# Two-layer trunk mixing delta rule, differential attention, convolution and memory attention

A Trainium2 kernel in Tile, and a series of changes to it. Each change is traced through the code, then its result is given.

`run_jobs` streams each job's weights in four quarters from HBM, splits them into F32R `hi` and `lo` parts, and multiplies them with activation slices split the same way, accumulating in a two-slot PSUM pool `pp`. Between quarters `tick` advances Python generator tasks, which emit the evacuation, normalisation, attention, scan and store work on TensorE and the other engines. Most working tiles come from one tag `t` with `NSLOT` slots of 774 floats per partition, and activation halves come from the tags `h0` and `h1` with 16 slots each. Code is emitted under `tc.manual_schedule()`, Tile derives the semaphores from reads and writes, and `ready`, `until` and the `st` dictionaries decide when a job or a task may emit its next instructions.

## The inputs

The reference program's inputs, by name, type and shape:

~~~text
x_prompt: float32 [1, 256, 2048]
x_sample: float32 [1, 512, 2048]
mem_prompt: float32 [1, 256, 2048]
mem_sample: float32 [1, 256, 2048]
norm_pre: float32 [2, 2048]
norm_post: float32 [2, 2048]
norm_mem: float32 [2, 2048]
w_in: float32 [2, 2048, 7184]
gdn_conv: float32 [2, 5, 1536]
gdn_A_log: float32 [2, 2, 4]
gdn_dt_bias: float32 [2, 2, 4]
gdn_norm: float32 [2, 128]
diff_lambda: float32 [2, 4, 64]
diff_norm: float32 [2, 128]
conv_w: float32 [2, 3, 512]
w_mem_kv: float32 [2, 2048, 1024]
w_out: float32 [2, 2048, 2048]
~~~

## The kernel

This version passes the check below. Parts that the changes do not touch are left out, as marked.

~~~python
import math
from contextlib import ExitStack
import numpy as np
import concourse.bass as bass
import concourse.tile as tile
from concourse import mybir
F32 = mybir.dt.float32
F32R = mybir.dt.float32r
I32 = mybir.dt.int32
AF = mybir.ActivationFunctionType
ALU = mybir.AluOpType
AX = mybir.AxisListType
PSUM = bass.MemoryType.PSUM
DRAM = bass.MemoryType.DRAM
P = 128
D = 2048
KT = D // P
NS, NP = 512, 256
T = NS + NP
NCH = T // P
DEPTH = 2
NMEM = 256
EPS = 1e-6
GROUPS = ((0, NS, 0, 4), (NS, NP, 4, 2))
COL = dict(aq=0, ak=512, av=1024, az=1552, bq=2064, bk=2576, bv=3088, bz=3600,
           cb=4112, cc=4624, cx=5136, cz=5648, mq=6160, mz=6672)
DECO, BETO = 1536, 1544
PARTS = dict(A=("ak", "aq", "av", "az"), B=("bq", "bk", "bv", "bz"), C=("cc", "cx", "cb", "cz"), M=("mq", "mz"))
def unit_order():
    u = [(p, h) for h in range(3) for g in "ABCM" for p in PARTS[g]]
    return u + [(p, 3) for p in PARTS["A"] + PARTS["B"] + ("cc", "cx", "mq", "mz", "cb", "cz")]
UNITS = unit_order()
UIDX = {u: i for i, u in enumerate(UNITS)}
NU = len(UNITS)
YORD = [0, 4, 8, 12, 1, 5, 9, 13, 2, 6, 10, 14, 3, 7, 15, 11]
NSLOT = 24
TICK = 0.6
class Job:
    def __init__(self, src, segs, out, done=None, ready=None, wscale=None, start=None):
        self.src, self.segs, self.out, self.done, self.ready = src, segs, out, done, ready
        self.wscale, self.start = wscale, start
        self.w = [None] * 4
class Task:
    def __init__(self, gen):
        self.gen, self.need, self.wait = gen, 0, 0
class Trunk:
    def __init__(self, ctx, tc, io):
        self.ctx, self.tc, self.nc, self.io = ctx, tc, tc.nc, io
        self.uid = 0
        self.cst = ctx.enter_context(tc.tile_pool(name="cst", bufs=1))
        self.hp = ctx.enter_context(tc.tile_pool(name="hp", bufs=KT))
        self.wp = ctx.enter_context(tc.tile_pool(name="wp", bufs=3))
        self.sm = ctx.enter_context(tc.tile_pool(name="sm", bufs=2))
        self.pp = ctx.enter_context(tc.tile_pool(name="pp", bufs=2, space=PSUM))
        self.ps = ctx.enter_context(tc.tile_pool(name="ps", bufs=4, space=PSUM))
        self.dr = ctx.enter_context(tc.tile_pool(name="dr", bufs=2, space=DRAM))
        self.tasks = []
        self.jobs = []
    def nm(self, s):
        self.uid += 1
        return f"{s}_{self.uid}"
    def small(self, m, tag, bufs=None):
        return self.sm.tile([P, m], F32, tag=tag, name=self.nm(tag), bufs=bufs)
    def psl(self):
        return self.ps.tile([P, 512], F32, tag="s", name=self.nm("s"))
    def ppt(self):
        return self.pp.tile([P, 1024], F32, tag="pp", name=self.nm("pp"))
    def sc(self, name="t"):
        return self.wk.tile([P, 774], F32, tag="t", name=self.nm(name), bufs=NSLOT)
    def sc3(self, name="t"):
        return self.sc(name)[:, :T].rearrange("p (n c) -> p n c", n=NCH)
    def hslot(self, g):
        return self.hp.tile([P, 2, GROUPS[g][1]], F32R, tag=f"h{g}", name=self.nm(f"h{g}"))
    def spawn(self, gen, front=False):
        t = Task(gen)
        if front:
            self.tasks.insert(0, t)
        else:
            self.tasks.append(t)
    def tick(self):
        room = 4
        for t in list(self.tasks):
            if t.wait > 0:
                t.wait -= 1
                continue
            if t.need > room:
                continue
            room -= t.need
            try:
                r = next(t.gen)
            except StopIteration:
                self.tasks.remove(t)
                continue
            t.need, t.wait = r if isinstance(r, tuple) else (r or 0, 0)
    def until(self, cond):
        n = 0
        while not cond():
            self.tick()
            n += 1
            assert n < 2000, "a task waits for something that never comes"
    def wload(self, i):
        if i < len(self.quarters):
            job, q = self.quarters[i]
            rf = self.wp.tile([P, 4, P], F32, tag="raw", name=self.nm("raw"))
            self.nc.sync.dma_start(rf, job.src[:, 4 * q:4 * q + 4, :])
            job.w[q] = rf
    def wsplit(self, i):
        if i >= len(self.quarters):
            return
        nc = self.nc
        job, q = self.quarters[i]
        rf = job.w[q]
        hi = self.wp.tile([P, 4, P], F32R, tag="hi", name=self.nm("hi"))
        lo = self.wp.tile([P, 4, P], F32R, tag="lo", name=self.nm("lo"))
        if job.wscale is None:
            nc.scalar.copy(hi, rf)
            nc.vector.tensor_tensor(lo, rf, hi.bitcast(F32), ALU.subtract)
        else:
            for j in range(4):
                w = job.wscale[:, 4 * q + j:4 * q + j + 1]
                nc.scalar.activation(hi[:, j, :], rf[:, j, :], AF.Copy, scale=w)
                nc.vector.scalar_tensor_tensor(lo[:, j, :], rf[:, j, :], w, hi[:, j, :].bitcast(F32),
                                               ALU.mult, ALU.subtract)
        job.w[q] = (hi, lo)
    def run_jobs(self):
        nc = self.nc
        self.quarters = [(job, q) for job in self.jobs for q in range(4)]
        for i in range(3):
            self.wload(i)
        for i in range(2):
            self.wsplit(i)
        work = 1.0
        for i, (job, q) in enumerate(self.quarters):
            if q == 0 and job.start is not None:
                job.start()
            if work >= TICK or q == 0:
                self.tick()
                work = 0.0
            work += sum(GROUPS[g][1] for g in job.segs) / T
            self.wload(i + 3)
            self.wsplit(i + 2)
            if job.ready is not None:
                self.until(lambda: job.ready(q))
            if q == 0:
                job.ps = job.out()
            hi, lo = job.w[q]
            for j in range(4):
                k = 4 * q + j
                for w, x in ((hi, 0), (hi, 1), (lo, 0)):
                    for g in job.segs:
                        o, n = GROUPS[g][:2]
                        nc.tensor.matmul(job.ps[:, o:o + n], w[:, j, :], job.H[g][k][:, x, :],
                                         start=(k == 0 and w is hi and x == 0), stop=(k == KT - 1 and w is lo))
            if q == 3 and job.done is not None:
                job.done(job.ps)
        self.until(lambda: not self.tasks)
    def job(self, src, segs, out, H, **kw):
        j = Job(src, segs, out, **kw)
        j.H = H
        self.jobs.append(j)
        return j
    def load_consts(self):
        nc, io, cst = self.nc, self.io, self.cst
        def ld(name, shape, src):
            t = cst.tile(shape, F32, name=name)
            nc.gpsimd.dma_start(t, src)
            return t
        self.nmem = cst.tile([P, DEPTH, KT], F32, name="nmem_s")
        nc.scalar.dma_start(self.nmem, io["nmem"])
        m = ld("masks_s", [P, 6, P], io["masks"])
        self.ident, self.LE, self.GT, self.GE, self.LT, self.ones = (m[:, i, :] for i in range(6))
        self.npre = ld("npre_s", [P, DEPTH, KT], io["npre"])
        self.npost = ld("npost_s", [P, DEPTH, KT], io["npost"])
        self.ropeC = ld("ropeC", [P, NS], io["rope_c"])
        self.ropeS = ld("ropeS", [P, NS], io["rope_s"])
        self.gconv = ld("gconv_s", [P, DEPTH, 12, 5], io["gconv"])
        self.cconv = ld("cconv_s", [P, DEPTH, 4, 3], io["cconv"])
        self.gn = ld("gnorm_s", [P, DEPTH], io["gnorm"])
        self.dn = ld("dnorm_s", [P, DEPTH], io["dnorm"])
        self.dtb = ld("dtb_s", [P, DEPTH, 8], io["dtb"].partition_broadcast(P))
        self.alog = ld("alog_s", [P, DEPTH, 8], io["alog"].partition_broadcast(P))
    def params(self):
        nc, cst = self.nc, self.cst
        lpt, prt = self.sc("lp"), self.sc("lpr")
        lp = lpt[:, 0:512].rearrange("p (l a c) -> p l a c", l=DEPTH, a=4)
        pr = prt[:, 0:256].rearrange("p (l a c) -> p l a c", l=DEPTH, a=2)
        nc.gpsimd.dma_start(lp, self.io["dlam"].partition_broadcast(P))
        self.gnw = cst.tile([P, DEPTH], F32, name="gnw")
        nc.vector.tensor_scalar(self.gnw, self.gn, 0.5, None, ALU.mult)
        self.dnw = cst.tile([P, DEPTH], F32, name="dnw")
        self.nA = cst.tile([P, DEPTH, 8], F32, name="nA")
        nc.scalar.activation(self.nA, self.alog, AF.Exp)
        nc.vector.tensor_scalar(self.nA, self.nA, -1.0, None, ALU.mult)
        self.nlam = cst.tile([P, DEPTH], F32, name="nlam")
        sm = cst.tile([P, DEPTH, 2], F32, name="lamsm")
        for l in range(DEPTH):
            li = 0.8 - 0.6 * math.exp(-0.3 * l)
            nc.vector.tensor_scalar(self.dnw[:, l:l + 1], self.dn[:, l:l + 1], 0.5 * (1.0 - li), None, ALU.mult)
            for j in range(2):
                nc.vector.tensor_tensor(pr[:, l, j, :], lp[:, l, 2 * j, :], lp[:, l, 2 * j + 1, :], ALU.mult)
        nc.vector.tensor_reduce(sm, pr, AX.X, ALU.add)
        nc.scalar.activation(sm, sm, AF.Exp)
        for l in range(DEPTH):
            li = 0.8 - 0.6 * math.exp(-0.3 * l)
            nc.vector.tensor_tensor(self.nlam[:, l:l + 1], sm[:, l, 1:2], sm[:, l, 0:1], ALU.subtract)
            nc.vector.tensor_scalar(self.nlam[:, l:l + 1], self.nlam[:, l:l + 1], -li, None, ALU.add)
    def rsqrt(self, s, m, tag="rs"):
        nc = self.nc
        y = self.small(m, tag + "y")
        t = self.small(m, tag + "t")
        nc.vector.tensor_scalar(y.bitcast(I32), s.bitcast(I32), 1, None, ALU.logical_shift_right)
        nc.vector.tensor_scalar(y.bitcast(I32), y.bitcast(I32), -1, 0x5F3759DF, ALU.mult, ALU.add)
        for _ in range(3):
            nc.vector.tensor_tensor(t, y, y, ALU.mult)
            nc.vector.scalar_tensor_tensor(t, t, -0.5, s, ALU.mult, ALU.mult)
            nc.vector.scalar_tensor_tensor(y, t, 1.5, y, ALU.add, ALU.mult)
        return y
    def rstd_rows(self, acc, off, width, out):
        nc = self.nc
        nch = width // P
        yield 1
        ps = self.psl()
        for n in range(nch):
            nc.tensor.matmul(ps[:, n:n + 1], acc[:, off + n * P:off + (n + 1) * P], self.ones[:, 0:1])
        s = self.small(nch, "nbs")
        nc.vector.tensor_scalar(s, ps[:, :nch], 1.0 / D, EPS, ALU.mult, ALU.add)
        y = self.rsqrt(s, nch, "nb")
        dgt = self.sc("dg")
        dg = dgt[:, :width].rearrange("p (n c) -> p n c", n=nch)
        nc.vector.tensor_tensor(dg, self.ident.unsqueeze(1).to_broadcast([P, nch, P]),
                                y.unsqueeze(2).to_broadcast([P, nch, P]), ALU.mult)
        yield 2
        for o in range(0, width, 512):
            w = min(512, width - o)
            pb = self.psl()
            nc.tensor.matmul(pb[:, :w], self.ones, dgt[:, o:o + w])
            nc.scalar.copy(out[:, off + o:off + o + w], pb[:, :w])
    def split(self, slot, t):
        nc = self.nc
        nc.scalar.copy(slot[:, 0, :], t)
        nc.vector.tensor_tensor(slot[:, 1, :], t, slot[:, 0, :].bitcast(F32), ALU.subtract)
    def memory_jobs(self):
        nc, io = self.nc, self.io
        W = 2 * NMEM
        self.kTd = [self.dr.tile([P, 4, W], F32, tag=f"kTd{l}", name=f"kTd{l}", bufs=1) for l in range(DEPTH)]
        self.vd = [self.dr.tile([P, 4, 512], F32, tag=f"vd{l}", name=f"vd{l}", bufs=1) for l in range(DEPTH)]
        H = [[], None]
        self.mem_rb, self.kv_done = None, 0
        def load():
            acc = self.sc("macc")
            mt = []
            for k in range(KT):
                t = self.sc("mem")[:, :W]
                nc.sync.dma_start(t, io["memT"][k * P:(k + 1) * P, :])
                mt.append(t)
            for q in range(4):
                for k in range(4 * q, 4 * q + 4):
                    s = self.hslot(0)
                    H[0].append(s)
                    if k % 2:
                        nc.vector.tensor_copy(s[:, 0, :], mt[k])
                        nc.gpsimd.tensor_tensor(s[:, 1, :], mt[k], s[:, 0, :].bitcast(F32), ALU.subtract)
                    else:
                        self.split(s, mt[k])
                yield 0
            for k in range(KT):
                if k == 0:
                    nc.scalar.activation(acc[:, :W], mt[k], AF.Square)
                elif k % 2:
                    sq = self.sc("msq")[:, :W]
                    nc.gpsimd.tensor_tensor(sq, mt[k], mt[k], ALU.mult)
                    nc.vector.tensor_tensor(acc[:, :W], acc[:, :W], sq, ALU.add)
                else:
                    sq = self.sc("msq")[:, :W]
                    nc.scalar.activation(sq, mt[k], AF.Square)
                    nc.gpsimd.tensor_tensor(acc[:, :W], acc[:, :W], sq, ALU.add)
                if k % 8 == 7:
                    yield 0
            rb = self.sc("mrb")
            yield from self.rstd_rows(acc, 0, W, rb)
            self.mem_rb = rb
            yield 0
            self.params()
        def evac(l, c):
            def done(ps):
                def go():
                    while self.mem_rb is None:
                        yield 0
                    t = self.sc("kv")
                    nc.vector.tensor_tensor(t[:, :W], ps[:, :W], self.mem_rb[:, :W], ALU.mult)
                    self.kv_done += 1
                    if c < 4:
                        yield 0
                        nc.sync.dma_start(self.kTd[l][:, c, :], t[:, :W])
                        return
                    yield 1
                    pt = self.psl()
                    for m in range(4):
                        nc.tensor.transpose(pt[:, m * P:(m + 1) * P], t[:, m * P:(m + 1) * P], self.ident)
                    t2 = self.sc("kv2")
                    nc.scalar.copy(t2[:, :W], pt)
                    yield 0
                    nc.sync.dma_start(self.vd[l][:, :, (c - 4) * P:(c - 3) * P],
                                      t2[:, :W].rearrange("p (m c) -> p m c", m=4))
                self.spawn(go(), front=True)
            return done
        self.spawn(load())
        for l in range(DEPTH):
            for c in range(8):
                last = l == DEPTH - 1 and c == 7
                self.job(io["wkv"][l, c], (0,), self.ppt, H, done=evac(l, c), wscale=self.nmem[:, l, :],
                         ready=lambda q, i=8 * l + c: len(H[0]) >= 4 * q + 4 and self.kv_done >= i - 1,
                         start=(lambda: self.spawn(self.first_sample())) if last else
                               ((lambda: self.spawn(self.first_x())) if l == 0 and c == 2 else None))
    def first_x(self):
        nc, io = self.nc, self.io
        acc = self.sc("xacc")
        xs = self.xs = []
        self.x_rb = None
        for k in range(KT):
            t = self.sc("x")[:, :T]
            nc.sync.dma_start(t, io["xT"][k * P:(k + 1) * P, :])
            xs.append(t)
            if k % 2:
                yield 0
        for k in range(KT):
            if k == 0:
                nc.scalar.activation(acc[:, :T], xs[k], AF.Square)
            else:
                sq = self.sc("xsq")[:, :T]
                nc.scalar.activation(sq, xs[k], AF.Square)
                nc.gpsimd.tensor_tensor(acc[:, :T], acc[:, :T], sq, ALU.add)
            yield 0
        rb = self.sc("xrb")
        yield from self.rstd_rows(acc, 0, T, rb)
        yield 0
        for k in range(KT):
            nc.vector.scalar_tensor_tensor(xs[k], xs[k], self.npre[:, 0, k:k + 1], rb[:, :T], ALU.mult, ALU.mult)
            s = self.hslot(1)
            self.split(s, xs[k][:, NS:T])
            self.Hl[0][1].append(s)
            yield 0
        self.x_rb = rb
    def first_sample(self):
        for q in range(4):
            yield 0
            while self.x_rb is None:
                yield 0
            for k in range(4 * q, 4 * q + 4):
                s = self.hslot(0)
                self.split(s, self.xs[k][:, 0:NS])
                self.Hl[0][0].append(s)
    def decay_weights(self, l):
        nc = self.nc
        rawt = self.sc("dbraw")
        raw = rawt[:, 0:KT * 16].rearrange("p (k c) -> p k c", k=KT)
        nc.sync.dma_start(raw, self.io["wdb"][l])
        yield 0
        wt = self.wk.tile([P, 774], F32R, tag="t", name=self.nm("dbw"), bufs=NSLOT)
        w = self.dbw = wt[:, 0:KT * 32].rearrange("p (k c) -> p k c", k=KT)
        nc.scalar.copy(w[:, :, 0:16], raw)
        nc.vector.tensor_tensor(w[:, :, 16:32], raw, w[:, :, 0:16].bitcast(F32), ALU.subtract)
    def decay_products(self, l, g, H):
        nc, w = self.nc, self.dbw
        o, n = GROUPS[g][:2]
        ps = self.psl()
        for k in range(KT):
            for x in range(2):
                nc.tensor.matmul(ps[:32, :n], w[:, k, :], H[g][k][:, x, :],
                                 start=(k == 0 and x == 0), stop=(k == KT - 1 and x == 1))
        if self.dT is None:
            self.dT = self.sc("dT")
        nc.scalar.copy(self.dT[:32, o:o + n], ps[:32, :n])
# ... lines 374 to 414 left out
    def gate(self, ps):
        nc = self.nc
        g = self.sc("gate")
        nc.scalar.activation(g[:, :T], ps[:, :T], AF.Tanh, scale=0.5)
        nc.vector.scalar_tensor_tensor(g[:, :T], g[:, :T], 1.0, ps[:, :T], ALU.add, ALU.mult)
        return g
# ... lines 421 to 451 left out
    def store_y(self, l, yi, y):
        yield 0
        self.nc.sync.dma_start(self.yd[yi], y[:, :T])
        self.ydone.add((l, yi))
# ... lines 456 to 476 left out
    def A(self, l, h):
        st = {}
        def conv(flag, ti):
            return lambda ps: self.spawn(self.gdn_conv(l, ti, ps, self.sc3("a" + flag), st, flag), front=True)
        def gate(ps):
            def go():
                st["g"] = self.gate(ps)
                yield 0
            self.spawn(go(), front=True)
        return dict(ak=(lambda: self.spawn(self.gdn(l, h, st)), conv("k", 4 + h)), aq=(None, conv("q", h)),
                    av=(None, conv("v", 8 + h)), az=(None, gate))
    def gdn(self, l, h, st):
# ... lines 489 to 499 left out
        A = []
# ... lines 501 to 535 left out
        U = []
# ... lines 537 to 590 left out
    def gdn_inverse(self, wt, st):
# ... lines 592 to 600 left out
        ud = self.dr.tile([2, NCH, P, 32], F32, tag="ud", name=self.nm("ud"))
        nc.sync.dma_start(ud.rearrange("d n p c -> p d n c"), cd)
        yield 0
        ul = wk.tile([48, 32, 32], F32, tag="ul", name=self.nm("ul"), bufs=1)
# ... lines 605 to 619 left out
        xd = self.dr.tile([2, NCH, P, 32], F32, tag="xd", name=self.nm("xd"))
# ... lines 621 to 669 left out
        for n in range(NCH):
            for d in range(2):
                R, C = h64[d], h64[1 - d]
# ... lines 673 to 679 left out
        for n in range(NCH):
            for d in range(2):
                R, C = h64[d], h64[1 - d]
                nc.tensor.matmul(w3[R, n, :], z[C, n, :], wt[d][C, n, C])
        for d in range(2):
            R, C = h64[d], h64[1 - d]
            nc.vector.tensor_copy(wt[d][R, :, C], w3[R])
        st["inv"] = True
    def gdn_scan(self, h, dec, k, q, ktok, nv, W, A, nD, nDR, o):
        nc, wk = self.nc, self.wk
        chains = [(0, [0, 1, 2, 3]), (1, [3, 2, 1, 0]), (0, [4, 5]), (1, [5, 4])]
        S = [None] * 4
        seen = set()
        def add_o(n, src, sc=None):
            if n not in seen:
                if sc is None:
                    nc.vector.tensor_copy(o[:, n, :], src)
                else:
                    nc.vector.tensor_scalar(o[:, n, :], src, sc, None, ALU.mult)
                seen.add(n)
            elif sc is None:
                nc.vector.tensor_tensor(o[:, n, :], o[:, n, :], src, ALU.add)
            else:
                nc.vector.scalar_tensor_tensor(o[:, n, :], src, sc, o[:, n, :], ALU.mult, ALU.add)
        def quad(name):
            return self.sc(name)[:, 0:512].rearrange("p (a c) -> p a c", a=4)
        for step in range(4):
            act = [(ci, d, ch[step], step == len(ch) - 1) for ci, (d, ch) in enumerate(chains) if step < len(ch)]
            r = {}
            if step == 0:
                for ci, d, n, _ in act:
                    r[ci] = nv[:, n, :]
            else:
                yield 2
                rt = quad("r")
                pa = {}
                for i in range(0, len(act), 2):
                    pt = self.psl()
                    for j, (ci, d, n, _) in enumerate(act[i:i + 2]):
# ... lines 719 to 730 left out
            for ci, d, n, _ in act:
                nc.tensor.matmul(pb[:, ci * P:(ci + 1) * P], W[d][:, n, :], r[ci])
            for ci, d, n, last in act:
                nc.scalar.activation(xt[:, ci, :], pb[:, ci * P:(ci + 1) * P], AF.Copy, scale=nD[:, d, n:n + 1])
                if not last:
                    nc.vector.tensor_scalar(xrt[:, ci, :], pb[:, ci * P:(ci + 1) * P], nDR[:, d, n:n + 1], None, ALU.mult)
            yield 2
            pc = {}
            for i in range(0, len(act), 2):
                pt = self.psl()
                for j, (ci, d, n, last) in enumerate(act[i:i + 2]):
                    pc[ci] = pt[:, j * 256:(j + 1) * 256]
                    if not last:
                        nc.tensor.matmul(pc[ci][:, P:2 * P], ktok[:, n, :], xrt[:, ci, :])
                    nc.tensor.matmul(pc[ci][:, 0:P], A[d][:, n, :], xt[:, ci, :])
            for ci, d, n, last in act:
                if last:
                    continue
                src = pc[ci][:, P:2 * P]
                if step == 0:
                    S[ci] = wk.tile([P, P], F32, tag=f"S{ci}", name=self.nm("S"), bufs=1)
                    nc.vector.tensor_copy(S[ci], src)
                else:
                    nc.vector.scalar_tensor_tensor(S[ci], S[ci], dec["eT"][:, 2 * h + d, n:n + 1], src,
                                                   ALU.mult, ALU.add)
            for ci, d, n, _ in act:
                add_o(n, pc[ci][:, 0:P])
    def rope(self, t):
        nc = self.nc
        sw = self.sc("sw")
        mask = list(range(8, 16)) + list(range(8)) + list(range(16, 32))
        nc.vector.stream_shuffle(sw[:, :T], t, mask)
        for off, ln, _, _ in GROUPS:
            nc.gpsimd.tensor_tensor(t[:, off:off + ln], t[:, off:off + ln], self.ropeC[:, :ln], ALU.mult)
        yield 0
        for off, ln, _, _ in GROUPS:
            nc.gpsimd.tensor_tensor(sw[:, off:off + ln], sw[:, off:off + ln], self.ropeS[:, :ln], ALU.mult)
        yield 0
        nc.gpsimd.tensor_tensor(t, t, sw[:, :T], ALU.add)
        yield (0, 1)
    def B(self, l, h):
        nc = self.nc
        st = {}
        def qk(flag, scale):
            def done(ps):
                def go():
                    t = self.sc("b" + flag)
                    nc.scalar.activation(t[:, :T], ps[:, :T], AF.Copy, scale=scale)
                    yield 0
                    yield from self.rope(t[:, :T])
                    st[flag] = t
                self.spawn(go(), front=True)
            return done
        def vdone(ps):
            def go():
                vT = self.sc("vT")
                nc.scalar.copy(vT[:, :T], ps[:, :T])
                yield 2
                v = self.sc3("bv")
                for off, ln, n0, nn in GROUPS:
                    pt = self.psl()
                    for n in range(nn):
                        nc.tensor.transpose(pt[:, n * P:(n + 1) * P], vT[:, (n0 + n) * P:(n0 + n + 1) * P], self.ident)
                    nc.scalar.copy(v[:, n0:n0 + nn, :].rearrange("p n c -> p (n c)"), pt[:, :ln])
                st["v"] = v
            self.spawn(go(), front=True)
        def gate(ps):
            def go():
                st["g"] = self.gate(ps)
                yield 0
            self.spawn(go(), front=True)
        return dict(bq=(lambda: self.spawn(self.diff(l, h, st)), qk("q", 0.125)), bk=(None, qk("k", 1.0)),
                    bv=(None, vdone), bz=(None, gate))
    def diff(self, l, h, st):
        while "k" not in st or "q" not in st:
            yield 0
        o = self.sc3("bo")
        st["n"] = 0
        t = Task(self.diff_group(l, GROUPS[0], st, o))
        self.tasks.append(t)
        yield from self.diff_group(l, GROUPS[1], st, o)
        while st["n"] < 2:
            yield 0
        yield from self.head_norm_out(o, None, self.dnw[:, l:l + 1], st, l, 4 + h)
    def diff_group(self, l, group, st, o):
# ... lines 816 to 818 left out
        for qb in range(nn):
# ... lines 820 to 823 left out
            E = [self.sc("E")[:, :ln] for _ in range(2)]
# ... lines 825 to 840 left out
            PT = self.sc("PT")
# ... lines 842 to 855 left out
        def start():
            kv = [self.sc("mk")[:, :2 * NMEM], self.sc("mv")[:, :512].rearrange("p (m c) -> p m c", m=4)]
            nc.sync.dma_start(kv[0], self.kTd[l][:, h, :])
            nc.sync.dma_start(kv[1], self.vd[l][:, :, h * P:(h + 1) * P])
            st["kv"] = kv
        def qdone(ps):
            def go():
                q = self.sc("mq")
                nc.scalar.copy(q[:, :T], ps[:, :T])
                st["q"] = q
                yield 0
            self.spawn(go(), front=True)
            self.spawn(self.mem(l, h, st))
        def gate(ps):
            def go():
                st["g"] = self.gate(ps)
                yield 0
            self.spawn(go(), front=True)
        return dict(mq=(start, qdone), mz=(None, gate))
    def mem(self, l, h, st):
# ... lines 876 to 881 left out
        for p in range(3):
# ... lines 883 to 907 left out
            PT = self.sc("mPT")
# ... lines 909 to 923 left out
        def cc(ps):
            def go():
                st["c"] = self.sc("cc")
                nc.scalar.copy(st["c"][:, :T], ps[:, :T])
                yield 0
            self.spawn(go(), front=True)
# ... lines 930 to 944 left out
        def cbd(ps):
            def go():
                y, acc = self.sc("cy"), st.pop("a")
                nc.vector.scalar_tensor_tensor(y[:, 0:NS], ps[:, 0:NS], 0.5, acc[:, 0:NS], ALU.mult, ALU.mult)
                nc.vector.scalar_tensor_tensor(y[:, NS:T], ps[:, NS:T], 0.5, acc[:, 513:769], ALU.mult, ALU.mult)
                st["y"] = y
                yield 0
            self.spawn(go(), front=True)
        def cz(ps):
            def go():
                g = self.gate(ps)
                y = st.pop("y")
                nc.vector.tensor_tensor(y[:, :T], y[:, :T], g[:, :T], ALU.mult)
                yield from self.store_y(l, 8 + i, y)
            self.spawn(go(), front=True)
        return dict(cc=(None, cc), cx=(None, cx), cb=(None, cbd), cz=(None, cz))
    def layer_jobs(self, l, first):
        io = self.io
        heads = {}
        H = self.Hl[l]
        self.Y[l] = [[], []]
        def part(name, h):
            g = name[0].upper()
            if (g, h) not in heads:
                heads[g, h] = getattr(self, g)(l, h)
            return heads[g, h][name]
        pss = {}
        def grab(i):
            def get():
                if i not in pss:
                    pss[i] = self.ppt()
                return pss[i]
            return get
        for gi, g in enumerate(first):
            for i in range(2):
                n, h = UNITS[i]
                s, d = part(n, h)
                def start(s=s, gi=gi, g=g, i=i):
                    if gi == 0 and i == 0:
                        self.yd = [self.dr.tile([P, T], F32, tag=f"y{k}", name=self.nm("y"), bufs=1) for k in range(KT)]
                        if s is not None:
                            s()
                    if i == 0:
                        if gi == 0:
                            self.spawn(self.decay_weights(l))
                            self.tick()
                            self.tick()
                        self.until(lambda: len(H[g]) == KT)
                        self.decay_products(l, g, H)
                        if gi == 1:
                            self.spawn(self.decays(l), front=True)
                self.job(io["wu"][l, i], (g,), grab(i), H, start=start, done=d if gi == 1 else None,
                         ready=lambda q, g=g: len(H[g]) >= 4 * q + 4)
        for i in range(2, NU):
            n, h = UNITS[i]
            s, d = part(n, h)
            if i == NU - 1:
                assert s is None
                s = lambda: self.spawn(self.y_split(l, 0))
            self.job(io["wu"][l, i], (0, 1), self.ppt, H, start=s, done=d)
        self.out_jobs(l)
    def y_split(self, l, g):
        nc = self.nc
        off, ln = GROUPS[g][:2]
        yield 0
        for i, yi in enumerate(YORD):
            while (l, yi) not in self.ydone:
                yield 0
            t = self.sc("yl")
            nc.sync.dma_start(t[:, :ln], self.yd[yi][:, off:off + ln])
            s = self.hslot(g)
            self.split(s, t[:, :ln])
            self.Y[l][g].append(s)
            if i % 4 == 3:
                yield 0
    def out_jobs(self, l):
        nc, io = self.nc, self.io
        Y = self.Y[l]
        st = dict(ys=[None] * KT, acc=None)
        def evac(m, g):
            off, ln = GROUPS[g][:2]
            def done(ps):
                def go():
                    if st["ys"][m] is None:
                        st["ys"][m] = self.sc("ys")
                    if st["acc"] is None:
                        st["acc"] = self.sc("acc")
                    y, acc = st["ys"][m][:, off:off + ln], st["acc"][:, off:off + ln]
                    nc.vector.tensor_copy(y, ps[:, off:off + ln])
                    if m == 0:
                        nc.scalar.activation(acc, ps[:, off:off + ln], AF.Square)
                    else:
                        sq = self.sc("osq")[:, :ln]
                        nc.scalar.activation(sq, ps[:, off:off + ln], AF.Square)
                        nc.gpsimd.tensor_tensor(acc, acc, sq, ALU.add)
                    if m == KT - 1:
                        self.spawn(self.finish(l, g, st))
                    yield 0
                self.spawn(go(), front=True)
            return done
        for g in range(2):
            for m in range(KT):
                start = None
                if g == 0 and m == 1:
                    start = lambda: self.spawn(self.y_split(l, 1))
                self.job(io["wo"][l, m], (g,), self.ppt, Y, start=start, done=evac(m, g),
                         ready=lambda q, g=g: len(Y[g]) >= 4 * q + 4)
    def finish(self, l, g, st):
        nc, io = self.nc, self.io
        last = l == DEPTH - 1
        off, ln = GROUPS[g][:2]
        ys = [y[:, off:off + ln] for y in st["ys"]]
        xin = io["xT"] if l == 0 else self.xd
        xout = io["yT"] if last else self.xd
        rb = self.sc("orb")
        xs = {}
        def load(m):
            if m < KT:
                xs[m] = self.sc("xl")[:, :ln]
                nc.sync.dma_start(xs[m], xin[m * P:(m + 1) * P, off:off + ln])
        load(0)
        load(1)
        yield from self.rstd_rows(st["acc"], off, ln, rb)
        yield 0
        acc = None if last else self.sc("acc2")
        for m in range(KT):
            load(m + 2)
            nc.vector.scalar_tensor_tensor(ys[m], ys[m], self.npost[:, l, m:m + 1], rb[:, off:off + ln],
                                           ALU.mult, ALU.mult)
            (nc.vector if m % 2 else nc.gpsimd).tensor_tensor(ys[m], ys[m], xs.pop(m), ALU.add)
            nc.sync.dma_start(xout[m * P:(m + 1) * P, off:off + ln], ys[m])
            if not last:
                a = acc[:, off:off + ln]
                if m == 0:
                    nc.scalar.activation(a, ys[m], AF.Square)
                else:
                    sq = self.sc("fsq")[:, :ln]
                    nc.scalar.activation(sq, ys[m], AF.Square)
                    nc.gpsimd.tensor_tensor(a, a, sq, ALU.add)
            if m % 2:
                yield 0
        if last:
            return
        rb = self.sc("orb2")
        yield from self.rstd_rows(acc, off, ln, rb)
        yield 0
        for m in range(KT):
            nc.vector.scalar_tensor_tensor(ys[m], ys[m], self.npre[:, l + 1, m:m + 1], rb[:, off:off + ln],
                                           ALU.mult, ALU.mult)
            s = self.hslot(g)
            self.split(s, ys[m])
            self.Hl[l + 1][g].append(s)
            if m % 2:
                yield 0
    def run(self):
        tc, nc = self.tc, self.nc
        self.dec, self.Y, self.ydone, self.dT = {}, {}, set(), None
        self.xd = self.dr.tile([D, T], F32, tag="xd2", name="xd2", bufs=1)
        self.Hl = [[[], []] for _ in range(DEPTH)]
        with tc.tile_pool(name="wk", bufs=1) as wk:
            self.wk = wk
            with tc.manual_schedule():
                self.load_consts()
                self.memory_jobs()
                for l in range(DEPTH):
                    self.layer_jobs(l, (1, 0) if l == 0 else (0, 1))
                self.run_jobs()
def body(tc, io):
    with ExitStack() as ctx:
        Trunk(ctx, tc, io).run()
def host_arrays(x_prompt, x_sample, mem_prompt, mem_sample, norm_pre, norm_post, norm_mem, w_in, gdn_conv,
                gdn_A_log, gdn_dt_bias, gdn_norm, diff_lambda, diff_norm, conv_w, w_mem_kv, w_out):
    def f(a):
        return np.asarray(a)
    def c(a):
        return np.ascontiguousarray(a)
    def cols(w, o, n):
        return w[:, o:o + n].reshape(KT, P, n).transpose(1, 0, 2)
    w_in, w_kv, w_o = f(w_in), f(w_mem_kv), f(w_out)
    a = {}
# ... lines 1125 to 1127 left out
    db = [DECO + 4 * d + h for h in range(4) for d in range(2)] + [BETO + 4 * d + h for h in range(4) for d in range(2)]
    a["wdb"] = c(w_in[:, :, db].reshape(DEPTH, KT, P, 16).transpose(0, 2, 1, 3))
    a["wkv"] = np.stack([np.stack([cols(w_kv[l], P * i, P) for i in range(8)]) for l in range(DEPTH)])
    rows = np.concatenate([np.arange(P) + P * k for k in YORD])
    a["wo"] = np.stack([np.stack([cols(w_o[l][rows], P * i, P) for i in range(KT)]) for l in range(DEPTH)])
    for n, v in (("npre", norm_pre), ("npost", norm_post), ("nmem", norm_mem)):
        a[n] = c(f(v).reshape(DEPTH, KT, P).transpose(2, 0, 1))
    a["gconv"] = c(f(gdn_conv).reshape(DEPTH, 5, 12, P).transpose(3, 0, 2, 1))
    a["cconv"] = c(f(conv_w).reshape(DEPTH, 3, 4, P).transpose(3, 0, 2, 1))
# ... lines 1137 to 1139 left out
    a["alog"] = c(f(gdn_A_log).transpose(0, 2, 1).reshape(DEPTH, 8))
    a["dlam"] = c(f(diff_lambda))
    i = np.arange(P)
    t, s = i[:, None], i[None, :]
    a["masks"] = c(np.stack([t == s, t <= s, t > s, t >= s, t < s, t >= 0 * s], axis=1).astype(np.float32))
    inv = (500000.0 ** (-np.arange(0, 16, 2, dtype=np.float64) / 16)).astype(np.float32)
    ang = (np.arange(NS, dtype=np.float32)[None, :] * inv[:, None]).astype(np.float64)
    rc, rs = np.ones((P, NS), np.float32), np.zeros((P, NS), np.float32)
    for j in (0, 64):
        rc[j:j + 8] = rc[j + 8:j + 16] = np.cos(ang)
# ... lines 1150 to 1153 left out
def build(arrays):
    import concourse.bacc as bacc
    nc = bacc.Bacc("TRN2", target_bir_lowering=False, num_devices=1)
    io = {n: nc.dram_tensor(n, a.shape, mybir.dt.from_np(a.dtype), kind="ExternalInput").ap() for n, a in arrays.items()}
    io["yT"] = nc.dram_tensor("yT", (D, T), F32, kind="ExternalOutput").ap()
    with tile.TileContext(nc) as tc:
        body(tc, io)
    return nc
def kernel(**inputs):
    from concourse import bass_utils
    arrays = host_arrays(**inputs)
    nc = build(arrays)
    res = bass_utils.run_bass_kernel_spmd(nc, [arrays], core_ids=[0])
    yT = np.asarray(res.results[0]["yT"])
    y_sample = np.ascontiguousarray(yT[:, :NS].T)[None]
    y_prompt = np.ascontiguousarray(yT[:, NS:].T)[None]
    return y_prompt, y_sample
~~~

## The check

Each version is built for the chip and then run in the instruction-level simulator with its race detector on. The run must end, and the outputs must be finite and agree with the reference within bounds. A version can fail by a data race (a PSUM bank conflict among them), a semaphore race, a deadlock, NaN or inf, wrong values, a read of memory that it has not written, or a refusal by the build. The simulator fills memory that was never written with NaN and refuses most reads of bytes that still belong to an earlier tile. Tile gives a tile its slot at its first write; tiles of one tag take their slots in the order in which the code first writes them, while other ready work may be reordered; a deadlock over slots is found when the kernel is built.

## Change 1, to the kernel above

~~~diff
--- before.py
+++ after.py
@@ -255,13 +255,8 @@
                 mt.append(t)
             for q in range(4):
                 for k in range(4 * q, 4 * q + 4):
-                    s = self.hslot(0)
-                    H[0].append(s)
-                    if k % 2:
-                        nc.vector.tensor_copy(s[:, 0, :], mt[k])
-                        nc.gpsimd.tensor_tensor(s[:, 1, :], mt[k], s[:, 0, :].bitcast(F32), ALU.subtract)
-                    else:
-                        self.split(s, mt[k])
+                    H[0].append(self.hslot(0))
+                    self.split(H[0][k], mt[k])
                 yield 0
             for k in range(KT):
                 if k == 0:
~~~

The change sends every memory slice through `self.split`, where odd `k` used `nc.vector.tensor_copy` and `nc.gpsimd.tensor_tensor`, and it indexes the new slot as `H[0][k]`. Two things are to be checked: whether `H[0][k]` is always the slot appended just before, and whether both halves of each slot are written before any matmul of `memory_jobs` reads them.

`H = [[], None]` starts empty, and only `load` appends to `H[0]`, once per trip. The loops `for q in range(4)` and `for k in range(4 * q, 4 * q + 4)` visit k = 0 to 15 in ascending order. Before `H[0].append(self.hslot(0))` on trip k the list holds exactly k entries, so index k is the new one. Tag `h0` has `bufs=KT`, 16 slots for these 16 tiles, so none of them recycles another's slot.

`split` writes `slot[:, 0, :]` with `nc.scalar.copy`, then `slot[:, 1, :]` with `nc.vector.tensor_tensor`, which reads the first half. Tile puts a semaphore on that cross-engine read. The widths agree: W is 512 and `GROUPS[0][1]` is 512.

No `yield` stands between the append and the split. When `ready` sees `len(H[0]) >= 4 * q + 4`, both writes of slots 0 to 4q+3 are already emitted. Quarter q's matmuls read slots 4q to 4q+3, so every read follows its writes and waits for them. Each `mem` tile still has its last reader in the square loop, so slot lifetimes in `t` are unchanged.

Verdict: it passes the check.

Result: the version passed the check.

## Change 2, on top of change 1

~~~diff
--- before.py
+++ after.py
@@ -34,7 +34,6 @@
 NU = len(UNITS)
 YORD = [0, 4, 8, 12, 1, 5, 9, 13, 2, 6, 10, 14, 3, 7, 15, 11]
 NSLOT = 24
-TICK = 0.6
 class Job:
     def __init__(self, src, segs, out, done=None, ready=None, wscale=None, start=None):
         self.src, self.segs, self.out, self.done, self.ready = src, segs, out, done, ready
@@ -129,14 +128,10 @@
             self.wload(i)
         for i in range(2):
             self.wsplit(i)
-        work = 1.0
         for i, (job, q) in enumerate(self.quarters):
             if q == 0 and job.start is not None:
                 job.start()
-            if work >= TICK or q == 0:
-                self.tick()
-                work = 0.0
-            work += sum(GROUPS[g][1] for g in job.segs) / T
+            self.tick()
             self.wload(i + 3)
             self.wsplit(i + 2)
             if job.ready is not None:
@@ -161,14 +156,14 @@
         return j
     def load_consts(self):
         nc, io, cst = self.nc, self.io, self.cst
-        def ld(name, shape, src):
-            t = cst.tile(shape, F32, name=name)
-            nc.gpsimd.dma_start(t, src)
+        m = cst.tile([P, 6, P], F32, name="masks")
+        nc.scalar.dma_start(m, io["masks"])
+        self.ident, self.LE, self.GT, self.GE, self.LT, self.ones = (m[:, i, :] for i in range(6))
+        def ld(name, shape, src, pool=cst):
+            t = pool.tile(shape, F32, name=name)
+            nc.scalar.dma_start(t, src)
             return t
-        self.nmem = cst.tile([P, DEPTH, KT], F32, name="nmem_s")
-        nc.scalar.dma_start(self.nmem, io["nmem"])
-        m = ld("masks_s", [P, 6, P], io["masks"])
-        self.ident, self.LE, self.GT, self.GE, self.LT, self.ones = (m[:, i, :] for i in range(6))
+        self.nmem = ld("nmem_s", [P, DEPTH, KT], io["nmem"])
         self.npre = ld("npre_s", [P, DEPTH, KT], io["npre"])
         self.npost = ld("npost_s", [P, DEPTH, KT], io["npost"])
         self.ropeC = ld("ropeC", [P, NS], io["rope_c"])
@@ -184,7 +179,7 @@
         lpt, prt = self.sc("lp"), self.sc("lpr")
         lp = lpt[:, 0:512].rearrange("p (l a c) -> p l a c", l=DEPTH, a=4)
         pr = prt[:, 0:256].rearrange("p (l a c) -> p l a c", l=DEPTH, a=2)
-        nc.gpsimd.dma_start(lp, self.io["dlam"].partition_broadcast(P))
+        nc.scalar.dma_start(lp, self.io["dlam"].partition_broadcast(P))
         self.gnw = cst.tile([P, DEPTH], F32, name="gnw")
         nc.vector.tensor_scalar(self.gnw, self.gn, 0.5, None, ALU.mult)
         self.dnw = cst.tile([P, DEPTH], F32, name="dnw")
@@ -245,7 +240,7 @@
         self.kTd = [self.dr.tile([P, 4, W], F32, tag=f"kTd{l}", name=f"kTd{l}", bufs=1) for l in range(DEPTH)]
         self.vd = [self.dr.tile([P, 4, 512], F32, tag=f"vd{l}", name=f"vd{l}", bufs=1) for l in range(DEPTH)]
         H = [[], None]
-        self.mem_rb, self.kv_done = None, 0
+        self.mem_rb = None
         def load():
             acc = self.sc("macc")
             mt = []
@@ -261,15 +256,11 @@
             for k in range(KT):
                 if k == 0:
                     nc.scalar.activation(acc[:, :W], mt[k], AF.Square)
-                elif k % 2:
-                    sq = self.sc("msq")[:, :W]
-                    nc.gpsimd.tensor_tensor(sq, mt[k], mt[k], ALU.mult)
-                    nc.vector.tensor_tensor(acc[:, :W], acc[:, :W], sq, ALU.add)
                 else:
                     sq = self.sc("msq")[:, :W]
                     nc.scalar.activation(sq, mt[k], AF.Square)
                     nc.gpsimd.tensor_tensor(acc[:, :W], acc[:, :W], sq, ALU.add)
-                if k % 8 == 7:
+                if k % 4 == 3:
                     yield 0
             rb = self.sc("mrb")
             yield from self.rstd_rows(acc, 0, W, rb)
@@ -283,7 +274,6 @@
                         yield 0
                     t = self.sc("kv")
                     nc.vector.tensor_tensor(t[:, :W], ps[:, :W], self.mem_rb[:, :W], ALU.mult)
-                    self.kv_done += 1
                     if c < 4:
                         yield 0
                         nc.sync.dma_start(self.kTd[l][:, c, :], t[:, :W])
@@ -304,7 +294,7 @@
             for c in range(8):
                 last = l == DEPTH - 1 and c == 7
                 self.job(io["wkv"][l, c], (0,), self.ppt, H, done=evac(l, c), wscale=self.nmem[:, l, :],
-                         ready=lambda q, i=8 * l + c: len(H[0]) >= 4 * q + 4 and self.kv_done >= i - 1,
+                         ready=lambda q: len(H[0]) >= 4 * q + 4,
                          start=(lambda: self.spawn(self.first_sample())) if last else
                                ((lambda: self.spawn(self.first_x())) if l == 0 and c == 2 else None))
     def first_x(self):
@@ -762,7 +752,6 @@
             nc.gpsimd.tensor_tensor(sw[:, off:off + ln], sw[:, off:off + ln], self.ropeS[:, :ln], ALU.mult)
         yield 0
         nc.gpsimd.tensor_tensor(t, t, sw[:, :T], ALU.add)
-        yield (0, 1)
     def B(self, l, h):
         nc = self.nc
         st = {}
~~~

The change calls `tick` once per quarter, moves constant loads to the scalar queue, computes all memory squares alike, and drops `kv_done` and the last `yield` of `rope`. Two things are to be checked: whether each `ppt` buffer's reader in `evac` can run before the matmul that reuses that buffer, and whether `sc` slots are freed in time for their next writers under the new tick order.

Pool `pp` has `bufs=2`, and each memory job takes one `ppt`. Its only reader is the multiply in `evac`, emitted once `self.mem_rb` is set. With one tick per quarter, quarters 0–3 (job 0) emit the splits. Quarters 4–7 (job 1) emit the squares, since `k % 4 == 3` yields four times. Quarter 8 (job 2) brings `load` only to `yield 1` in `rstd_rows`. `ready` tests only `len(H[0])`, already 16, so job 2's matmuls are emitted with both readers still missing.

`tc.manual_schedule()` keeps the emitted order, and the Trainium skill's TensorE page has matmuls start in program order. Job 2's first matmul needs a third `pp` slot. Jobs 0 and 1 hold both until their multiplies, which need `mem_rb`. That needs the `self.ones` matmuls of `rstd_rows`, emitted at quarters 9 and 10 behind the waiting matmul. The circle is closed. `hi` follows: quarters 8, 9 and 10 hold its 3 slots, so ScalarE stops at quarter 11's split.

The `sc` slots are not what stops it: `macc` and 16 `mem` tiles take 17 of 24, and ScalarE and GpSimd free each `msq`. The build finds a deadlock.

Verdict: it deadlocks.

Result: the version deadlocked.

~~~text
DeadlockException: Deadlock detected!
Tile pp_89_474 (needed by I-475, InstMatmult from kernel.py::147) is waiting for a slot of tag 'pp' of pool 'pp' (bufs=2); all of that tag's slots are held by pp_32_192, pp_60_335.
Tile hi_98_515 (needed by I-517, InstActivation from kernel.py::120) is waiting for a slot of tag 'hi' of pool 'wp' (bufs=3); all of that tag's slots are held by hi_73_398, hi_80_434, hi_87_464.
If the tiles on a line above must be live at the same time, raise bufs= for their tag or give some of them another tag.
  line 1149, in kernel: nc = build(arrays)
  line 1143, in build: with tile.TileContext(nc) as tc:
~~~

## Change 3, to the kernel above

~~~diff
--- before.py
+++ after.py
@@ -33,7 +33,8 @@
 UIDX = {u: i for i, u in enumerate(UNITS)}
 NU = len(UNITS)
 YORD = [0, 4, 8, 12, 1, 5, 9, 13, 2, 6, 10, 14, 3, 7, 15, 11]
-NSLOT = 24
+NSLOT = 22
+NW = 4
 TICK = 0.6
 class Job:
     def __init__(self, src, segs, out, done=None, ready=None, wscale=None, start=None):
@@ -49,7 +50,7 @@
         self.uid = 0
         self.cst = ctx.enter_context(tc.tile_pool(name="cst", bufs=1))
         self.hp = ctx.enter_context(tc.tile_pool(name="hp", bufs=KT))
-        self.wp = ctx.enter_context(tc.tile_pool(name="wp", bufs=3))
+        self.wp = ctx.enter_context(tc.tile_pool(name="wp", bufs=NW))
         self.sm = ctx.enter_context(tc.tile_pool(name="sm", bufs=2))
         self.pp = ctx.enter_context(tc.tile_pool(name="pp", bufs=2, space=PSUM))
         self.ps = ctx.enter_context(tc.tile_pool(name="ps", bufs=4, space=PSUM))
@@ -125,9 +126,9 @@
     def run_jobs(self):
         nc = self.nc
         self.quarters = [(job, q) for job in self.jobs for q in range(4)]
-        for i in range(3):
+        for i in range(NW):
             self.wload(i)
-        for i in range(2):
+        for i in range(NW - 1):
             self.wsplit(i)
         work = 1.0
         for i, (job, q) in enumerate(self.quarters):
@@ -137,8 +138,8 @@
                 self.tick()
                 work = 0.0
             work += sum(GROUPS[g][1] for g in job.segs) / T
-            self.wload(i + 3)
-            self.wsplit(i + 2)
+            self.wload(i + NW)
+            self.wsplit(i + NW - 1)
             if job.ready is not None:
                 self.until(lambda: job.ready(q))
             if q == 0:
@@ -1072,7 +1073,8 @@
             nc.vector.scalar_tensor_tensor(ys[m], ys[m], self.npost[:, l, m:m + 1], rb[:, off:off + ln],
                                            ALU.mult, ALU.mult)
             (nc.vector if m % 2 else nc.gpsimd).tensor_tensor(ys[m], ys[m], xs.pop(m), ALU.add)
-            nc.sync.dma_start(xout[m * P:(m + 1) * P, off:off + ln], ys[m])
+            if m:
+                nc.sync.dma_start(xout[(m - 1) * P:m * P, off:off + ln], ys[m - 1])
             if not last:
                 a = acc[:, off:off + ln]
                 if m == 0:
@@ -1083,9 +1085,9 @@
                     nc.gpsimd.tensor_tensor(a, a, sq, ALU.add)
             if m % 2:
                 yield 0
+        nc.sync.dma_start(xout[D - P:D, off:off + ln], ys[KT - 1])
         if last:
             return
-        rb = self.sc("orb2")
         yield from self.rstd_rows(acc, off, ln, rb)
         yield 0
         for m in range(KT):
~~~

The change deepens the weight prefetch to `NW = 4`, cuts `NSLOT` to 22, issues each `finish` store one step later, and reuses `rb` instead of allocating `orb2`. Two things are to be checked: whether 22 `sc` slots cover every tile live around `finish` without a circular wait, and whether every first-pass reader of `rb` is ordered before the second `rstd_rows` overwrites it.

Take `finish(0, 1)`, spawned as layer 1 begins. Its 16 `ys` tiles are needed until the `npre` loop, and now `orb` is too; `acc2` is needed until the second `rstd_rows`. `start` has emitted `dbw` and `dT` after two ticks, which bring `finish` only to `yield 1`. Group 1's `decay_products` uses both again, after `len(H[g]) == KT`, which needs the `npre` loop's appends. That makes 20. By m = 1, `load(2)` and `load(3)` have filled two `xl` tiles: 22. The `Square` into `fsq` needs a 23rd.

ScalarE stands at that `Square`. GpSimd's accumulate waits for `sq`, and the m = 2 add that frees one `xl` is behind it. The next `wsplit` puts `nc.scalar.copy(hi, rf)` behind the `Square`, so VectorE waits at the `lo` subtract, ahead of the m = 3 add that frees the other `xl`. The remaining 20 are released only by code after this loop. No slot comes free.

The `rb` reuse is ordered: all 16 first-pass readers are emitted before the second `nc.scalar.copy(out[...` and Tile tracks the overwrite. Execution never gets there; the build finds a deadlock.

Verdict: it deadlocks.

Result: the version deadlocked.

~~~text
DeadlockException: Deadlock detected!
Tile fsq_2638_15700 (needed by I-15701, InstActivation from kernel.py::1084) is waiting for a slot of tag 't' of pool 'wk' (bufs=22); all of that tag's slots are held by acc2_2635_15689, dT_2621_15627, dbw_2616_15586, orb_2617_15589, xl_2636_15690, xl_2637_15695, ys_2056_12842, ys_2095_12979, ys_2118_13077, ys_2133_13155, ys_2148_13233, ys_2163_13311, ys_2178_13389, ys_2193_13467, ys_2208_13545, ys_2223_13623, ys_2238_13701, ys_2253_13779, ys_2268_13857, ys_2283_13935, ys_2298_14013, ys_2313_14091.
If the tiles on a line above must be live at the same time, raise bufs= for their tag or give some of them another tag.
  line 1167, in kernel: nc = build(arrays)
  line 1161, in build: with tile.TileContext(nc) as tc:
~~~
